# A change to a kernel

A Trainium2 kernel in raw Bass. Each change is traced through the code before it is run; then its result is given, and at the end why.

## The inputs

From the reference program:

~~~python
D_MODEL = 1024
BATCH = 1
SEQ = 1024
DEPTH = 1
D_MIX = D_MODEL
D_PLE = 256
DA = D_MIX // 2
HA = 4
DA_V = DA // HA
DA_QK = DA_V // 2
DB = D_MIX - DA
HB = 16
DB_H = DB // HB
D_IN = 3 * DA + 3 * DB
GRID_W = 64
WIN_R = 8
WIN_C = 16
Q_COLS = 16
K_COLS = 32
ROPE_THETA = 10000.0
EPS = 1e-6
Q_BLOCK = 128
NEG = -1e30
N_GROUPS = 4
EXPERTS_PER_GROUP = 8
N_EXPERTS = N_GROUPS * EXPERTS_PER_GROUP
TOP_K = 2
D_EXPERT = 512
MOE_BLOCK = 128
DEPTH_2 = 2
CHUNK = 64
D_MIX_2 = D_MODEL
D_RET = D_MIX_2 // 2
D_SB = D_MIX_2 - D_RET
RET_HEADS = 4
RET_HEAD_DIM = D_RET // RET_HEADS
SB_HEADS = 8
SB_HEAD_DIM = D_SB // SB_HEADS
ROPE_BASE = 10000.0
ADA_SCALE = 0.2
SPLIT_SIZES = [D_RET] * 4 + [D_SB] * 4
D_IN_2 = sum(SPLIT_SIZES)
_drawn_inputs = setup_inputs
def setup_inputs(seed=0):
    out = dict(first_inputs(seed))
    for name, value in second_inputs(seed + 1).items():
        if name != "x":
            out[name + "_2"] = value
    return out
def setup_inputs(seed=0):
    import zlib
    import numpy as np
    out = dict(_drawn_inputs(seed))
    spreads = {}
    factors = {'g_qa': 2.821,
     'g_ka': 2.707,
     'lam_q1': 2.734,
     'lam_k2': 6.045,
     'g_sub': 3.097,
     'g_qb': 8.0,
     'g_kb': 8.0,
     'rpb': 3.646,
     'g_ffn': 2.7,
     'g_plg': 8.0,
     'g_ple': 6.71,
     'norm_g_2': 8.0,
     'b_ada_2': 4.494,
     'final_g_2': 2.797}
    for name, (base, spread) in spreads.items():
        noise = np.random.default_rng([zlib.crc32(name.encode()), seed]).standard_normal(out[name].shape)
        drawn = base * np.exp(spread * noise) if base else spread * noise
        out[name] = __import__('jax').numpy.asarray(drawn.astype(out[name].dtype))
    for name, factor in factors.items():
        out[name] = (out[name] * factor).astype(out[name].dtype)
    return out
~~~

## The kernel

This version passes the check below. Parts that the changes do not touch are left out, as marked.

~~~python
import concourse.bass as bass
import numpy as np
from concourse import mybir
from contextlib import ExitStack
F = mybir.dt.float32
R = mybir.dt.float32r
BF = mybir.dt.bfloat16
I32 = mybir.dt.int32
ACT = mybir.ActivationFunctionType
ALU = mybir.AluOpType
X = mybir.AxisListType.X
P = 128
SEQ = 1024
DM = 1024
NT = SEQ // P
# ... lines 16 to 42 left out
def dense_phase(nc, k, tag, src, w, dst, kinds, gain=None, shift=None, rope=None, head=None,
                head_gain=None, resid=None, gate=None, times=None, order=None):
    C = len(kinds)
    order = order or list(range(C))
    kinds = [kinds[o] for o in order]
# ... lines 48 to 50 left out
    has_norm = [q in ("norm", "normrope") for q in kinds]
    has_rope = [q in ("normrope", "rope") for q in kinds]
# ... lines 53 to 58 left out
    with ExitStack() as stack:
# ... lines 60 to 73 left out
        w_hi, w_lo, product, out_ready = (s.sem(n) for n in ("w_hi", "w_lo", "product", "out_ready"))
# ... lines 75 to 91 left out
            if any(has_rope):
                RD = rope[2]
                cos_t = s.sb("cos", [P, NT, RD // 2])
                sin_t = s.sb("sin", [P, NT, RD])
                consts.append((cos_t[:], rope[0].rearrange("(t p) d -> p t d", p=P)))
                consts.append((sin_t[:], rope[1].rearrange("(t p) d -> p t d", p=P)))
            hg = {}
            for c, row in head_gain.items():
                hg[c] = s.sb(f"hg{c}", [P, head[c]])
                consts.append((hg[c][:], row_to_all(row, head[c])))
        if extras:
            rt = [s.sb(f"rt{p}", [P, CH]) for p in range(2)]
            mid = [s.sb(f"mid{p}", [P, CH]) for p in range(2)]
            mid_done = s.sem("mid_done")
            if times is not None:
                tt = [s.sb(f"tt{p}", [P, CH]) for p in range(2)]
                sg = s.sb("sg", [P, CH])
                sg_done = s.sem("sg_done")
            if gate is not None:
                gate_b = s.sb("gate", [P, DM])
                consts.append((gate_b[:], row_to_all(gate, DM)))
        n_extra = 32 if times is not None else 16
        block = s.block()
        w_v = w.rearrange("(k p) n -> p k n", p=P)
        @block.sync
        def _(sp):
            for to, of in rows:
                sp.dma_start(to, of).then_inc(rows_loaded, 16)
            for i in range(4):
                kts = slice(i * KT // 4, (i + 1) * KT // 4)
                sp.dma_start(raw[:, 0, kts, :], w_v[:, kts, columns(0)]).then_inc(first_loaded[i], 16)
            for to, of in consts:
                sp.dma_start(to, of).then_inc(consts_loaded, 16)
            sp.dma_start(raw[:, 1, :, :], w_v[:, :, columns(1)]).then_inc(raw_loaded[1], 16)
            def load_extra(c, t, p):
                rows = bass.ds(t * P, P)
                sp.dma_start(rt[p][:], resid[rows, columns(c)]).then_inc(extra_loaded[p], 16)
                if times is not None:
                    sp.dma_start(tt[p][:], times[rows, columns(c)]).then_inc(extra_loaded[p], 16)
            def tile(c, t, p, ahead):
                sp.wait_ge(out_ready, c * NT + t + 1)
                sp.dma_start(dst[bass.ds(t * P, P), columns(c)], out[p][:]).then_inc(stored[p], 16)
                if extras and ahead is not None:
                    load_extra(*ahead, p)
            if extras:
                for p in range(2):
                    load_extra(0, p, p)
            for c in range(C):
                if c + 2 < C:
                    sp.wait_ge(w_lo, KT * (c + 1))
                    sp.dma_start(raw[:, c % 2, :, :], w_v[:, :, columns(c + 2)]).then_inc(raw_loaded[c % 2], 16)
                with sp.Fori(0, NT // 2 - 1) as j:
                    for p in range(2):
                        tile(c, 2 * j + p, p, (c, 2 * j + p + 2))
                for p in range(2):
                    tile(c, NT - 2 + p, p, (c + 1, p) if c + 1 < C else None)
            for p in range(2):
                sp.wait_ge(stored[p], 16 * C * NT // 2)
        @block.gpsimd
        def _(pool):
            for p in range(2):
                pool.dma_start(x[p][:], src[p * P:(p + 1) * P, :]).then_inc(x_loaded[p], 16)
            with pool.Fori(0, NT // 2 - 1) as j:
                for p in range(2):
                    pool.wait_ge(x_turned, 2 * j + p + 1)
                    pool.dma_start(x[p][:], src[bass.ds((2 * j + p + 2) * P, P), :]).then_inc(x_loaded[p], 16)
        @block.scalar
        def _(act):
            def split(c, kt):
                act.copy(wh[:, c % 2, bass.ds(kt, 1), :], raw[:, c % 2, bass.ds(kt, 1), :]).then_inc(w_hi, 1)
            def scale(t, p, j):
                if norm:
                    act.wait_ge(x_loaded[p], 16 * (j + 1))
                    act.activation(junk[:], x[p][:], ACT.Square, accum_out=ss[:, bass.ds(t, 1)]).then_inc(x_ss, 1)
                    act.wait_ge(x_ms, t + 1)
                    act.activation(sd[:, bass.ds(t, 1)], ms[:, bass.ds(t, 1)], ACT.Sqrt).then_inc(x_sd, 1)
            def take(t, p):
                act.wait_ge(x_turned, t + 1)
                act.copy(xh[:, :, bass.ds(t * P, P)], psT[p].rearrange("p (k n) -> p k n", k=KT)).then_inc(x_hi, 1)
            def post(c, t, p, j):
# ... lines 172 to 177 stand in the diff
                    else:
                        act.activation(out[p][:], k.ps[:, 2 + p, :], ACT.Silu).then_inc(out_ready, 1)
                elif is_head[c]:
                    act.copy(y[p][:], k.ps[:, 2 + p, :]).then_inc(h_val, 1)
                    if has_norm[c]:
                        act.activation(y2[p][:], k.ps[:, 2 + p, :], ACT.Square).then_inc(hd_sq, 1)
                        n = before(has_norm, c) + t
                        act.wait_ge(hd_ms, n + 1)
                        G = CH // head[c]
                        act.activation(hsd[:, 0:G], hms[:, 0:G], ACT.Sqrt).then_inc(hd_sd, 1)
                elif kind == "gated":
                    if not isinstance(t, int) or c * NT + t > 0:
                        act.wait_ge(mid_done, c * NT + t)
                    act.activation(sg[:], k.ps[:, 2 + p, :], ACT.Sigmoid).then_inc(sg_done, 1)
            act.preload_act_table(ACT.Sqrt if norm or any(has_norm) else ACT.Sigmoid if times is not None else ACT.Copy)
            scale(0, 0, 0)
            scale(1, 1, 0)
            take(0, 0)
            for kt in range(KT):
                act.wait_ge(first_loaded[kt * 4 // KT], 16)
                split(0, kt)
            for c in range(C):
                if kinds[c] == "silu":
                    act.preload_act_table(ACT.Silu)
                if c + 1 < C:
                    act.wait_ge(raw_loaded[(c + 1) % 2], 16 * ((c + 2) // 2))
                if c == 0:
                    with act.Fori(0, NT // 2 - 1) as j:
# ... lines 206 to 225 stand in the diff
                dve.wait_ge(w_hi, c * KT + kt + 1)
                dve.tensor_tensor(wl[:, c % 2, bass.ds(kt, 1), :], raw[:, c % 2, bass.ds(kt, 1), :],
                                  wh[:, c % 2, bass.ds(kt, 1), :].bitcast(F), ALU.subtract).then_inc(w_lo, 1)
            def scale(t, p):
                one = bass.ds(t, 1)
                if norm:
                    dve.wait_ge(x_ss, t + 1)
                    dve.tensor_scalar(ms[:, one], ss[:, one], 1.0 / DM, EPS, ALU.mult, ALU.add).then_inc(x_ms, 1)
                    dve.wait_ge(x_sd, t + 1)
                    dve.reciprocal(rs[:, one], sd[:, one]).then_inc(x_rs, 1)
                    dve.wait_ge(x_rs, t + 1)
                    last = dve.scalar_tensor_tensor(out=x[p][:], in0=x[p][:], scalar=rs[:, one], in1=gain_b[:],
                                                    op0=ALU.mult, op1=ALU.mult)
                    if shift is not None:
                        last.then_inc(x_scaled, 1)
                        dve.wait_ge(x_scaled, t + 1)
                        last = dve.tensor_tensor(x[p][:], x[p][:], shift_b[:], ALU.add)
                    last.then_inc(x_ready, 1)
            def take(t, p):
                dve.wait_ge(x_hi, t + 1)
                cols = bass.ds(t * P, P)
                dve.tensor_tensor(xl[:, :, cols], psT[p].rearrange("p (k n) -> p k n", k=KT),
# ... lines 248 to 253 stand in the diff
                    if has_norm[c]:
                        D = head[c]
                        G = CH // D
                        yv = y[p][:].rearrange("p (g d) -> p g d", d=D)
                        dve.wait_ge(hd_sq, n + 1)
                        dve.tensor_reduce(hss[:, 0:G], y2[p][:].rearrange("p (g d) -> p g d", d=D), X,
                                          ALU.add).then_inc(hd_ss, 1)
                        dve.wait_ge(hd_ss, n + 1)
                        dve.tensor_scalar(hms[:, 0:G], hss[:, 0:G], 1.0 / D, EPS, ALU.mult, ALU.add).then_inc(hd_ms, 1)
                        dve.wait_ge(hd_sd, n + 1)
                        dve.reciprocal(hrs[:, 0:G], hsd[:, 0:G]).then_inc(hd_rs, 1)
                        dve.wait_ge(hd_rs, n + 1)
                        dve.tensor_tensor(yv, yv, hrs[:, 0:G].rearrange("p (g o) -> p g o", o=1).to_broadcast([P, G, D]),
                                          ALU.mult).then_inc(hd_scaled, 1)
                        dve.wait_ge(hd_scaled, n + 1)
                        gb = hg[c][:].rearrange("p (o d) -> p o d", o=1).to_broadcast([P, G, D])
                        if not has_rope[c]:
                            dve.wait_ge(stored[p], 16 * (c * NT // 2 + j))
                            dve.tensor_tensor(out[p][:].rearrange("p (g d) -> p g d", d=D), yv, gb,
                                              ALU.mult).then_inc(out_ready, 1)
                        else:
                            dve.tensor_tensor(yv, yv, gb, ALU.mult).then_inc(hd_gained, 1)
                            dve.wait_ge(hd_gained, r + 1)
                    if has_rope[c]:
                        dve.wait_ge(stored[p], 16 * (c * NT // 2 + j))
                        G, Hf = CH // RD, RD // 2
                        y4 = y[p][:].rearrange("p (g a d) -> p g a d", a=2, d=Hf)
                        c4 = cos_t[:, bass.ds(t, 1), :].rearrange("p o (a d) -> p o a d", a=1).to_broadcast([P, G, 2, Hf])
                        dve.tensor_tensor(y2[p][:].rearrange("p (g a d) -> p g a d", a=2, d=Hf), y4, c4,
                                          ALU.mult).then_inc(hd_cos, 1)
                        s4 = sin_t[:, bass.ds(t, 1), :].rearrange("p o (a d) -> p o a d", a=2).to_broadcast([P, G, 2, Hf])
                        dve.tensor_tensor(z[p][:].rearrange("p (g a d) -> p g a d", a=2, d=Hf), y4[:, :, ::-1, :], s4,
                                          ALU.mult).then_inc(hd_sin, 1)
                        dve.wait_ge(hd_cos, r + 1)
                        dve.wait_ge(hd_sin, r + 1)
                        dve.tensor_tensor(out[p][:], y2[p][:], z[p][:], ALU.add).then_inc(out_ready, 1)
                elif kinds[c] == "resid":
                    dve.wait_ge(extra_loaded[p], n_extra * (c * NT // 2 + j + 1))
                    dve.wait_ge(product, g + 1)
                    dve.wait_ge(stored[p], 16 * (c * NT // 2 + j))
                    if gate is None:
                        dve.tensor_tensor(out[p][:], k.ps[:, 2 + p, :], rt[p][:], ALU.add).then_inc(out_ready, 1)
                    else:
                        dve.tensor_tensor(mid[p][:], k.ps[:, 2 + p, :], gate_b[:, columns(c)],
                                          ALU.mult).then_inc(mid_done, 1)
                        dve.wait_ge(mid_done, g + 1)
                        dve.tensor_tensor(out[p][:], mid[p][:], rt[p][:], ALU.add).then_inc(out_ready, 1)
                elif kinds[c] == "gated":
                    dve.wait_ge(extra_loaded[p], n_extra * (c * NT // 2 + j + 1))
                    dve.wait_ge(sg_done, g + 1)
                    dve.wait_ge(stored[p], 16 * (c * NT // 2 + j))
                    dve.tensor_tensor(mid[p][:], sg[:], tt[p][:], ALU.mult).then_inc(mid_done, 1)
                    dve.wait_ge(mid_done, g + 1)
                    dve.tensor_tensor(out[p][:], mid[p][:], rt[p][:], ALU.add).then_inc(out_ready, 1)
            if rows:
                dve.wait_ge(rows_loaded, 16 * len(rows))
            scale(0, 0)
            scale(1, 1)
            take(0, 0)
            with dve.Fori(0, KT) as kt:
                split(0, kt)
            if consts:
                dve.wait_ge(consts_loaded, 16 * len(consts))
            for c in range(C):
                if c > 0 and c + 1 < C:
                    dve.wait_ge(product, c * NT)
                if c == 0:
                    with dve.Fori(0, NT // 2 - 1) as j:
# ... lines 322 to 341 stand in the diff
                p = t % 2
                if norm:
                    pe.wait_ge(x_ready, t + 1)
                else:
                    pe.wait_ge(x_loaded[p], 16 * (t // 2 + 1))
                if t >= 2:
                    pe.wait_ge(x_lo, t - 1)
                for kt in range(KT):
                    last = pe.transpose(psT[p][:, kt * P:(kt + 1) * P], x[p][:, kt * P:(kt + 1) * P], k.ident[:])
                last.then_inc(x_turned, 1)
            def multiply(c, b, t):
                p = t % 2
                for kt in range(KT):
                    if isinstance(c, int) and t == 0:
                        pe.wait_ge(w_lo, kt + 1)
                    tok = slice(t * P, (t + 1) * P)
                    o = k.ps[:, 2 + p, :]
                    wb = [v[:, bass.ds(b, 1), kt, :].rearrange("p o n -> p (o n)") for v in (wh, wl)]
                    pe.matmul(o, xh[:, kt, tok], wb[0], start=(kt == 0), stop=False)
                    pe.matmul(o, xh[:, kt, tok], wb[1], start=False, stop=False)
                    last = pe.matmul(o, xl[:, kt, tok], wb[0], start=False, stop=(kt == KT - 1))
                last.then_inc(product, 1)
            turn(0)
            for t in range(NT):
                if t + 1 < NT:
                    turn(t + 1)
                pe.wait_ge(x_lo, t + 1)
                if t >= 2:
                    pe.wait_ge(out_ready, t - 1)
                multiply(0, 0, t)
            with pe.Fori(1, C) as c:
                pe.wait_ge(w_lo, c * KT + KT)
                b = pe.snap(c % 2)
                for t in range(NT):
                    pe.wait_ge(out_ready, c * NT + t - 1)
                    multiply(c, b, t)
N_GROUPS, PER_GROUP, TOP_K, D_EXPERT = 4, 8, 2, 512
N_EXPERTS = N_GROUPS * PER_GROUP
MAX_BLOCKS = SEQ * TOP_K // P + N_EXPERTS
LEAST_BLOCKS = SEQ * TOP_K // P
def router_phase(nc, k, src, gain, w_rg, w_re, consts, token_ids):
    NL = N_GROUPS + N_EXPERTS
    XB = 4
    rev, thresholds, block_no = consts[0:8], consts[8:16], consts[16:16 + MAX_BLOCKS]
    with ExitStack() as stack:
        s = Scope(nc, "rt", stack)
        x = [s.sb(f"x{q}", [P, DM]) for q in range(XB)]
        junk = s.sb("junk", [P, DM], BF)
        gain_b = s.sb("gain", [P, DM])
        xt = [s.sb(f"xt{p}", [P, DM]) for p in range(2)]
        wr = s.sb("wr", [P, KT, NL])
        ss, ms, sd, rs = (s.sb(n, [P, NT]) for n in ("ss", "ms", "sd", "rs"))
        L = s.sb("L", [P, NT, NL])
        tri, ones = s.sb("tri", [P, P]), s.sb("ones", [P, P])
        tok = s.sb("tok", [P, TOP_K, NT, 2], I32)
        spare = s.sb("spare", [P, MAX_BLOCKS, 2], I32)
        slot = s.sb("slot", [P, TOP_K, NT], I32)
        rev_b, thr_b, no_b = s.sb("rev", [P, 8]), s.sb("thr", [P, 8]), s.sb("no", [P, MAX_BLOCKS])
        gmax, gsum, gate, kmax = (s.sb(n, [P, NT]) for n in ("gmax", "gsum", "gate", "kmax"))
        gd, gexp, gkey, goh = (s.sb(n, [P, NT, N_GROUPS]) for n in ("gd", "gexp", "gkey", "goh"))
        grouped = s.sb("grouped", [P, NT, N_EXPERTS])
        sel, d1, key, low = (s.sb(n, [P, NT, PER_GROUP]) for n in ("sel", "d1", "key", "low"))
        oh = [s.sb(f"oh{i}", [P, NT, PER_GROUP]) for i in range(2)]
        top = [s.sb(f"top{i}", [P, NT]) for i in range(2)]
        dtop, etop, den, rden = (s.sb(n, [P, NT]) for n in ("dtop", "etop", "den", "rden"))
        M = [s.sb(f"M{i}", [P, NT, N_EXPERTS]) for i in range(2)]
        both = s.sb("both", [P, NT, N_EXPERTS])
        ahead = s.sb("ahead", [P, NT + 1, N_EXPERTS])
        more = s.sb("more", [P, N_EXPERTS, 8])
        blocks, upto, first = (s.sb(n, [P, N_EXPERTS]) for n in ("blocks", "upto", "first"))
        place, mine = (s.sb(n, [P, NT, N_EXPERTS]) for n in ("place", "mine"))
        slot_f = s.sb("slot_f", [P, NT])
        past = s.sb("past", [P, MAX_BLOCKS, N_EXPERTS])
        be_f = s.sb("be_f", [P, MAX_BLOCKS])
        psT = [k.ps[:, b:b + 2, :].rearrange("p b n -> p (b n)") for b in (0, 6)]
        ps_logit = k.ps[:, 2, 0:NT * NL]
        ps_rank = k.ps[:, 3, 0:NT * N_EXPERTS]
        ps_count = k.ps[:, 4, 0:N_EXPERTS]
        x_loaded, x_stored = s.pool_sems("x_loaded", XB), s.sems("x_stored", XB)
        gain_loaded, weights_loaded = s.sem("gain_loaded"), s.sem("weights_loaded")
# ... lines 422 to 461 left out
        def _(act):
# ... lines 463 to 468 left out
            def take(t, p):
# ... lines 470 to 472 left out
                act.copy(xt[p][:], psT[p]).then_inc(x_out, 1)
# ... lines 474 to 602 left out
def expert_phase(nc, k, w1, w3, w2):
    HK = KT // 2
    YK = D_EXPERT // P
    with ExitStack() as stack:
# ... lines 607 to 712 left out
        def _(act):
            def split_h(n, j):
# ... lines 715 to 717 left out
                act.copy(hi_h[j][:], raw_h[j][:]).then_inc(h_hi, 1)
            def split_y(n, j):
# ... lines 720 to 722 left out
                act.copy(hi_y[j][:], raw_y[j][:]).then_inc(y_hi, 1)
            def take_x(n):
# ... lines 725 to 727 left out
                act.copy(xh[:].rearrange("p k n -> p (k n)"), psX).then_inc(x_hi, 1)
            def block_n(n, first, last):
# ... lines 730 to 737 left out
                for j in range(2):
                    if not first:
                        act.wait_ge(y_used, 2 * (n - 1) + j + 1)
                        act.wait_ge(stored, 16 * (n - 1))
                        act.copy(y[:, j * CH:(j + 1) * CH], psY[j]).then_inc(y_out, 1)
                    split_y(n, j)
                act.wait_ge(hid_turned, n + 1)
                act.copy(hh[:].rearrange("p k n -> p (k n)"), psHT).then_inc(hid_hi, 1)
# ... lines 746 to 754 left out
            for j in range(2):
                act.wait_ge(y_used, 2 * (N2 + 1) + j + 1)
                act.wait_ge(stored, 16 * (N2 + 1))
                act.copy(y[:, j * CH:(j + 1) * CH], psY[j]).then_inc(y_out, 1)
# ... lines 759 to 841 left out
def diff_attention_phase(nc, k, proj, dst, lams, g_sub, rpb):
    TILES = HA * NT
    with ExitStack() as stack:
# ... lines 845 to 942 left out
        def _(act):
# ... lines 944 to 948 left out
            def take_turned(i):
                for b in range(2):
# ... lines 951 to 953 left out
                    act.copy(wT[:, b * CH:(b + 1) * CH], psT[b]).then_inc(wT_ready, 1)
# ... lines 955 to 1082 left out
def neighbourhood_phase(nc, k, proj, dst, consts):
    Q0, K0, V0, O0 = 3 * 512, 4 * 512, 5 * 512, 512
    QC = 4 * DB_H
    with ExitStack() as stack:
# ... lines 1087 to 1209 left out
        def _(act):
            act.preload_act_table(ACT.Exp)
            with act.Fori(0, QUADS) as q:
# ... lines 1213 to 1222 left out
                for b in range(2):
                    act.wait_ge(turned, 4 * q + b + 3)
                    act.copy(k_hi[:, b * CH:(b + 1) * CH], psT[b]).then_inc(taken, 1)
# ... lines 1226 to 1231 left out
                def take(g):
                    act.wait_ge(e_turned, 2 * g + 1)
                    act.wait_ge(multiplied, g)
                    act.copy(eT[0][:], psT[0]).then_inc(eT_ready, 1)
# ... lines 1236 to 1312 left out
def between_phase(nc, k, src, dst, p_src, w_ple, g_ple, ple, c, w_ada, b_ada, norm_g, mod):
# ... lines 1314 to 1316 left out
    with ExitStack() as stack:
# ... lines 1318 to 1321 left out
        mid_done, out_ready = s.sem("mid_done"), s.sem("out_ready")
# ... lines 1323 to 1328 left out
        turned, taken, product, prod_out, squared, meaned, rooted, inverted, factor_ready = (s.sem(n) for n in (
            "turned", "taken", "product", "prod_out", "squared", "meaned", "rooted", "inverted", "factor_ready"))
# ... lines 1331 to 1339 left out
        def _(sp):
            sp.dma_start(c_raw[:], c.rearrange("(k p) -> p k", p=P), allow_slow_non_contiguous=True).then_inc(c_loaded, 16)
            for i in range(LAYERS * KT):
# ... lines 1343 to 1351 left out
                if i % 2 == 0:
                    t = i // 2
                    if t >= 2:
                        sp.wait_ge(out_ready, t - 1)
# ... lines 1356 to 1363 left out
        def _(pool):
            for t in range(NT):
# ... lines 1366 to 1369 left out
                if t >= 2:
                    pool.wait_ge(out_ready, t - 1)
# ... lines 1372 to 1374 left out
        def _(pe):
            pe.wait_ge(c_done, 1)
            with pe.Fori(0, LAYERS) as l:
                for kt in range(KT):
# ... lines 1379 to 1401 left out
                    last.then_inc(product, 1)
        @block.scalar
        def _(act):
# ... lines 1405 to 1408 left out
            with act.Fori(0, NT // 2) as j:
                for p in range(2):
                    t = 2 * j + p
                    act.wait_ge(turned, t + 1)
                    act.copy(xT[p][:], psT).then_inc(taken, 1)
                    act.wait_ge(factor_ready, 2 * j)
                    for half in range(2):
                        act.wait_ge(product, 2 * t + half + 1)
                        act.copy(prod[p][:, half * CH:(half + 1) * CH], psY).then_inc(prod_out, 1)
# ... lines 1418 to 1423 left out
                    act.wait_ge(out_ready, t + 1)
# ... lines 1425 to 1429 left out
        def _(dve):
            dve.wait_ge(w_loaded, 32)
            with dve.Fori(0, LAYERS) as l:
                for i in range(PER_LAYER):
# ... lines 1434 to 1437 left out
                    dve.wait_ge(out_ready, t)
# ... lines 1439 to 1442 left out
                    dve.scalar_tensor_tensor(out=out[p][:], in0=expert[1][p][:], scalar=k.slot_w[:, 1, one], in1=mid[p][:],
                                             op0=ALU.mult, op1=ALU.add).then_inc(out_ready, 1)
# ... lines 1445 to 1461 left out
def retention_phase(nc, k, tag, proj, dst, decay, q_decay, k_decay, tile_decay):
    RET = HR * DR
    with ExitStack() as stack:
# ... lines 1465 to 1481 left out
        turned, taken, kd_done, scored, kv_done, qd_done, sm_done, state_done, product = (s.sem(n) for n in (
            "turned", "taken", "kd_done", "scored", "kv_done", "qd_done", "sm_done", "state_done", "product"))
# ... lines 1484 to 1508 left out
        def _(pe):
            with pe.Fori(0, HR) as h:
# ... lines 1511 to 1540 left out
                last.then_inc(product, 1)
        @block.scalar
        def _(act):
            def take(h):
                for i in range(4):
# ... lines 1546 to 1549 left out
                    act.copy((qT, kT)[i // 2][:, (i % 2) * CH:(i % 2 + 1) * CH], psT[i % 2]).then_inc(taken, 1)
# ... lines 1551 to 1564 left out
        def _(dve):
            dve.wait_ge(consts_loaded, 16 * 4)
            with dve.Fori(0, HR) as h:
# ... lines 1568 to 1573 left out
                dve.wait_ge(product, h)
# ... lines 1575 to 1596 left out
                dve.wait_ge(product, h + 1)
# ... lines 1598 to 1611 left out
def stick_breaking_phase(nc, k, tag, proj, dst, mask):
# ... lines 1613 to 1615 left out
    with ExitStack() as stack:
# ... lines 1617 to 1633 left out
        turned, taken, scored, copied, capped, exped, logged, softed, summed, weighed, w_done, w_turned, wT0, wT1, product, y_done = (
            s.sem(n) for n in ("turned", "taken", "scored", "copied", "capped", "exped", "logged", "softed", "summed",
                               "weighed", "w_done", "w_turned", "wT0", "wT1", "product", "y_done"))
# ... lines 1637 to 1673 left out
        def _(pe):
            pe.wait_ge(mask_done, 2)
            with pe.Fori(0, HS // 4) as r:
# ... lines 1677 to 1704 left out
                def multiply(m, a):
# ... lines 1706 to 1717 left out
                    if a:
                        last.then_inc(product, 1)
# ... lines 1720 to 1741 left out
        def _(act):
            act.wait_ge(mask_loaded, 16)
            act.copy(mask_r[:], mask_raw[:]).then_inc(mask_done, 1)
            act.copy(ident_r[:], k.ident[:]).then_inc(mask_done, 1)
            act.preload_act_table_set("natural_log_exp_and_others")
            with act.Fori(0, HS // 4) as r:
# ... lines 1748 to 1757 left out
                def copy_z(m, a):
                    if m < STEPS:
# ... lines 1760 to 1762 left out
                        act.copy(z[m % 3][:, a, 0:wide(m)], psZ[:, 0:wide(m)]).then_inc(copied, 1)
# ... lines 1764 to 1778 left out
                def take(m, a):
                    cols = slice(0, min(wide(m), CH))
                    act.wait_ge(w_turned, 2 * i0 + 2 * m + a + 1)
                    act.wait_ge(product, i0 + m)
                    act.copy(wT[a][:, cols], psT[a][0][:, cols]).then_inc(wT0, 1)
# ... lines 1784 to 1803 left out
        def _(dve):
            with dve.Fori(0, HS // 4) as r:
# ... lines 1806 to 1836 left out
                def take(m, a):
                    if wide(m) > CH:
                        dve.wait_ge(w_turned, 2 * i0 + 2 * m + a + 1)
                        dve.wait_ge(product, i0 + m)
                        dve.tensor_copy(wT[a][:, CH:wide(m)], psT[a][1][:, 0:wide(m) - CH]).then_inc(wT1, 1)
                def rows(m):
                    dve.wait_ge(product, i0 + m + 1)
# ... lines 1844 to 1904 left out
def build(nc, a, out):
    with ExitStack() as stack:
# ... lines 1907 to 1929 left out
        dense_phase(nc, k, "mix_in", x, a["w_in"][0], proj, ["normrope", "normrope", "copy", "norm", "norm", "copy"],
# ... lines 1931 to 1942 left out
        for l, (h_in, h_out) in enumerate(((h3, h4), (h4, h5))):
            dense_phase(nc, k, f"in{l}", h_in, a["w_in_2"][l], proj2,
                        ["rope", "rope", "copy", "silu", "copy", "copy", "copy", "silu"],
# ... lines 1946 to 1989 left out
~~~

## The check

Each version is built for the chip and then run in the instruction-level simulator with its race detector on. The run must end, and the outputs must be finite and agree with the reference within bounds. A version can fail by a data race, a semaphore race, a deadlock, NaN or inf, wrong values, a read of memory that it has not written, or a refusal by the build. The simulator fills memory that was never written with NaN and refuses most reads of bytes that still belong to an earlier tile.

## Change 1, to the kernel above

~~~diff
--- before.py
+++ after.py
@@ -172,6 +172,8 @@
                 kind = kinds[c]
                 act.wait_ge(product, c * NT + t + 1)
                 if kind in ("copy", "silu"):
+                    if c > 0 and kinds[c - 1] not in ("copy", "silu"):
+                        act.wait_ge(out_ready, c * NT)
                     act.wait_ge(stored[p], 16 * (c * NT // 2 + j))
                     if kind == "copy":
                         act.copy(out[p][:], k.ps[:, 2 + p, :]).then_inc(out_ready, 1)
@@ -206,20 +208,22 @@
                         for p in range(2):
                             take(2 * j + p + 1, 1 - p)
                             scale(2 * j + p + 2, p, j + 1)
-                            post(c, 2 * j + p, p, j)
                             if c + 1 < C:
                                 split(c + 1, 2 * j + p)
+                            post(c, 2 * j + p, p, j)
                     take(NT - 1, 1)
                     for p in range(2):
-                        post(c, NT - 2 + p, p, NT // 2 - 1)
                         if c + 1 < C:
                             split(c + 1, NT - 2 + p)
+                        post(c, NT - 2 + p, p, NT // 2 - 1)
                 else:
+                    if c + 1 < C:
+                        act.wait_ge(product, c * NT)
                     with act.Fori(0, NT // 2) as j:
                         for p in range(2):
-                            post(c, 2 * j + p, p, j)
                             if c + 1 < C:
                                 split(c + 1, 2 * j + p)
+                            post(c, 2 * j + p, p, j)
         @block.vector
         def _(dve):
             def split(c, kt):
@@ -248,6 +252,8 @@
                                   xh[:, :, cols].bitcast(F), ALU.subtract).then_inc(x_lo, 1)
             def post(c, t, p, j):
                 g = c * NT + t
+                if c > 0 and kinds[c] not in ("copy", "silu") and kinds[c - 1] in ("copy", "silu"):
+                    dve.wait_ge(out_ready, c * NT)
                 if is_head[c]:
                     n, r, h = before(has_norm, c) + t, before(has_rope, c) + t, before(is_head, c) + t
                     dve.wait_ge(h_val, h + 1)
@@ -322,20 +328,20 @@
                         for p in range(2):
                             take(2 * j + p + 1, 1 - p)
                             scale(2 * j + p + 2, p)
-                            post(c, 2 * j + p, p, j)
                             if c + 1 < C:
                                 split(c + 1, 2 * j + p)
+                            post(c, 2 * j + p, p, j)
                     take(NT - 1, 1)
                     for p in range(2):
-                        post(c, NT - 2 + p, p, NT // 2 - 1)
                         if c + 1 < C:
                             split(c + 1, NT - 2 + p)
+                        post(c, NT - 2 + p, p, NT // 2 - 1)
                 else:
                     with dve.Fori(0, NT // 2) as j:
                         for p in range(2):
-                            post(c, 2 * j + p, p, j)
                             if c + 1 < C:
                                 split(c + 1, 2 * j + p)
+                            post(c, 2 * j + p, p, j)
         @block.tensor
         def _(pe):
             def turn(t):
~~~

### Trace

1. The hunks in order.
 - ACT `post`, copy/silu branch: a new `act.wait_ge(out_ready, c * NT)` when chunk c-1 was not copy/silu.
 - ACT chunk loops: `split(c + 1, ...)` moves ahead of `post(c, ...)`; it reads `raw` and writes `wh[:, (c+1)%2]`. For c>0 a new `act.wait_ge(product, c * NT)`.
 - DVE `post`: a new `out_ready` wait at `c * NT` when the current kind is finished by DVE and the previous one by ACT.
 - DVE chunk loops: the same swap; its split writes `wl[:, (c+1)%2]`.
 - No new buffers, shapes or operands.

2. Does the early ACT split overwrite weights PE still reads? Take c=1: split(2, 0) writes `wh[:,0]`, last used by multiply(0, 0..7). Formerly post(1,0) waited `product` ≥ 9 first. Now `act.wait_ge(product, c * NT)` waits for 8, which is exactly all of chunk 0. PE's matmuls complete in order and the increment is on the last one of each tile. At c=6, C=8: wait 48, split(7) into slot 1, last used by chunk 5, whose products end at 48. For c=0, split(1) writes slot 1, with no earlier user. At c=C-1 there is no split and no wait.

3. `wl` on DVE has the same question. The kept line `if c > 0 and c + 1 < C: dve.wait_ge(product, c * NT)` stands ahead of the loop, so the swap loses nothing. DVE's earlier reads of `wh` are also finished: PE consumed their `w_lo` before those products.

4. `raw`: ACT waits `raw_loaded[(c + 1) % 2]` at `16 * ((c + 2) // 2)` before either loop. For c=1 that is raw_loaded[0] ≥ 16, the load of chunk 2, which SP issues at its c=0 after `w_lo` ≥ 8. DVE reads `raw` after `w_hi`, hence after that load. SP's next overwrite waits `w_lo` ≥ KT*(c+1), which follows both readers.

5. What did the old order give besides this? DVE did post(c-1,7), then split(c,7); PE chunk c needs `w_lo` ≥ c*8+8, so product(c,0) followed DVE's last post. That chain is gone. PE at t=0 waits only `out_ready` ≥ c*8-1, so tile 7 of c-1 may still be in flight when ACT reaches post(c,0).

6. Can `out_ready` then be raised by two engines out of order? Chunk c-1 norm, chunk c copy, c=2: DVE owes increment 16, ACT would add 17. ACT first waits `out_ready` ≥ 16, so its increment comes after. In reverse, c-1 copy and c norm or rope: DVE waits for c*8 before its first increment. Like kinds use one engine in order. At j>0 the wait is already met by the same total. So SP's `c * NT + t + 1` and PE's `c * NT + t - 1` each have one possible source.

7. Do data buffers depend on the lost chain? Tile 7 of c-1 uses p=1, tile 0 of c uses p=0: `out`, `y`, `y2`, `z`, `mid`, and PSUM banks 3 and 2 differ. Tile 1 of c writes bank 3 only after `out_ready` ≥ c*8, the end of tile 7. Each `out[p]` writer also waits `stored[p]`. For tile 0 that is 16*(c*4), covering tile 6.

8. Single buffers: `hsd` is written by ACT after `hd_ms` n+1; DVE issues that only after its earlier reciprocal, whose completion it waited for through `hd_rs`. `hms` is rewritten after DVE waited `hd_sd`. `sg` is rewritten after `mid_done` ≥ c*NT+t. None rests on w_lo.

9. Is there a cycle? In chunk c ACT waits product c*8: PE needs `w_lo` for c-1 (done), and `out_ready` up to c*8-2, from posts both engines have placed earlier. DVE split(c+1,0) waits `w_hi`, raised by ACT before post(c,0); ACT's norm post then waits `hd_ms`, which DVE gives after that split. In c=0, iteration 0: ACT take(1), scale(2), split(1,0), post(0,0); DVE follows the same sequence, and split needs nothing from a post. The new `out_ready` waits need only chunk c-1's last post, earlier in both programs, plus SP stores that depend on earlier tiles.

10. Table loads: an ACT copy moves under whatever set is active; the Trainium skill's ScalarE page says copy is filler present in every set, so the Silu preload does no harm.

11. Weighing: no fault found. The riskiest new access is the ACT write of `wh` ahead of post, closed by `act.wait_ge(product, c * NT)`; next is the handover of `out_ready`, closed by the two added waits. The forecast is a pass, with slight doubt over the left-out setup lines.

Verdict before the run: it passes the check (chance of passing: 90 in 100).

### Result

The version passed the check. It also gave the right result on a Trainium2 chip.

## Why change 1 passed

A near version failed with a semaphore race:

~~~text
SemaphoreRace: Activation (I-702) increments semaphore 127:mix_in_out_ready from 40 to 41 and is not ordered after SP (I-277)'s wait for it >= 40, which can be met by DVE (I-1219) (incremented it to 40) and also by this update: on hardware the wait may pass after either.
~~~

From that version to this one:

~~~diff
--- before.py
+++ after.py
@@ -173,4 +173,6 @@
                 act.wait_ge(product, c * NT + t + 1)
                 if kind in ("copy", "silu"):
+                    if c > 0 and kinds[c - 1] not in ("copy", "silu"):
+                        act.wait_ge(out_ready, c * NT)
                     act.wait_ge(stored[p], 16 * (c * NT // 2 + j))
                     if kind == "copy":
@@ -251,4 +253,6 @@
             def post(c, t, p, j):
                 g = c * NT + t
+                if c > 0 and kinds[c] not in ("copy", "silu") and kinds[c - 1] in ("copy", "silu"):
+                    dve.wait_ge(out_ready, c * NT)
                 if is_head[c]:
                     n, r, h = before(has_norm, c) + t, before(has_rope, c) + t, before(is_head, c) + t
~~~

The riskiest point is the handover of `out_ready` between engines. With `split` ahead of `post`, PE can start a chunk once `w_lo` is full, without the last DVE `post` of the chunk before. PE's own wait at t=0, `out_ready` ≥ c * NT - 1, leaves tile 7 open.

The near version shows the result. In mix_in, SP's wait `c * NT + t + 1` equals 40 at c=4, t=7, an increment owed by DVE (a norm chunk). The increment from 40 to 41 is ACT's copy of chunk 5, tile 0. Unordered, ACT's increment could satisfy SP's wait while DVE's write of `out[1]` was unfinished, so SP could store it early.

This version adds `act.wait_ge(out_ready, c * NT)` under `if c > 0 and kinds[c - 1] not in ("copy", "silu")`: ACT waits for 40 before it adds its own, so only DVE can supply the fortieth. The mirrored DVE wait covers copy followed by norm or rope; no message shows that direction failing.

The rule, that an increment which a wait does not count must be ordered after that wait or after the increments it counts, agrees with the message. The kernel before the change was protected by order: DVE's `post` of tile 7 preceded `split(c, 7)`, whose `w_lo` PE needed.

The trace in hindsight. The forecast was right, and by the real cause. Steps 5 and 6 decided it: step 5 found the lost chain through `w_lo`, and step 6 closed it with the two added waits. Its 16 and 17 at c=2 are the same case as the message's 40 and 41 at c=5. Recounted, the `product` bounds of 8 and 48, `raw_loaded` at 16, PE's c*8-1 and c*8-2, and the `stored` total of 16*(c*4) all agree with the printed lines. The run settles the doubt over the left-out setup lines for the simulator, and the stated chip run gave the right result too.

To carry over. When work that feeds a later stage is moved ahead of an engine's finishing step, check each semaphore that two engines increment in turn: where a wait counts one engine's last increment and not the next engine's, the engine taking over must, before adding its own, be ordered after the other's last increment or after the waits that count it.
